# A change to a kernel

A Trainium2 kernel in raw Bass. Each change is traced through the code before it is run; then its result is given, and at the end why.

## The inputs

From the reference program:

~~~python
D_MODEL = 2048
BATCH = 1
SEQ = 256
DEPTH = 1
GRID_W = 64
CTX_LEN = 256
EPS = 1e-6
MLA_HEADS = 8
MLA_NOPE = 128
MLA_ROPE = 64
MLA_V = 128
MLA_Q_RANK = 512
MLA_KV_RANK = 512
MLA_SCALE = (MLA_NOPE + MLA_ROPE) ** -0.5
ROPE_BASE = 10000.0
NA_HEADS = 4
NA_HEAD_DIM = 128
NA_KH = 8
NA_KW = 16
NA_SCALE = NA_HEAD_DIM ** -0.5
FN_GROUPS = 4
FN_CH = 128
MLA_WIDTH = MLA_HEADS * MLA_V
NA_WIDTH = NA_HEADS * NA_HEAD_DIM
FN_WIDTH = FN_GROUPS * FN_CH
MIX_WIDTH = MLA_WIDTH + NA_WIDTH + FN_WIDTH
IN_SPLITS = (MLA_Q_RANK, MLA_KV_RANK, MLA_ROPE, NA_WIDTH, NA_WIDTH, NA_WIDTH, FN_WIDTH)
IN_COLS = sum(IN_SPLITS)
D_FF = 5632
CONV_W = 3
Q_BLOCK = 128
HEAD_DIM = 64
A_Q_HEADS = 16
A_KV_HEADS = 4
A_GROUP = A_Q_HEADS // A_KV_HEADS
WINDOW = 128
B_HEADS = 16
BLOCK = 128
D_FF_2 = ((8 * D_MODEL // 3 + 255) // 256) * 256
A_Q_W = A_Q_HEADS * HEAD_DIM
A_KV_W = A_KV_HEADS * HEAD_DIM
B_W = B_HEADS * HEAD_DIM
IN_WIDTH = sum(IN_SPLITS_2)
_drawn_inputs = setup_inputs
def setup_inputs(seed=0):
    out = dict(first_inputs(seed))
    for name, value in second_inputs(seed + 1).items():
        if name != "x":
            out[name + "_2"] = value
    return out
def setup_inputs(seed=0):
    import zlib
    import numpy as np
    out = dict(_drawn_inputs(seed))
    spreads = {}
    factors = {'g_attn': 7.577,
     'g_ffn': 3.292,
     'g_q': 8.0,
     'g_kv': 8.0,
     'na_rpb': 8.0,
     'conv_b': 4.058,
     'norm_mix_g_2': 5.144,
     'sink_logits_2': 17.777,
     'norm_ffn_g_2': 4.065,
     'norm_final_g_2': 7.653}
    for name, (base, spread) in spreads.items():
        noise = np.random.default_rng([zlib.crc32(name.encode()), seed]).standard_normal(out[name].shape)
        drawn = base * np.exp(spread * noise) if base else spread * noise
        out[name] = __import__('jax').numpy.asarray(drawn.astype(out[name].dtype))
    for name, factor in factors.items():
        out[name] = (out[name] * factor).astype(out[name].dtype)
    return out
~~~

## The kernel

This version passes the check below. Parts that the changes do not touch are left out, as marked.

~~~python
from contextlib import ExitStack
import numpy as np
import concourse.bass as bass
from concourse import mybir
F32 = mybir.dt.float32
F32R = mybir.dt.float32r
ALU = mybir.AluOpType
ACT = mybir.ActivationFunctionType
AX_X = mybir.AxisListType.X
P = 128
D = 2048
T = 256
KT = D // P
FF = 5632
FT = FF // P
R = 4
LEAD = R
CH = 1024
GW = 512
CPG = KT // 2
EPS = 1e-6
BIG = 1e30
MLA_H, NOPE, ROPE, VD, RANK = 8, 128, 64, 128, 512
RT = RANK // P
MLA_SCALE = (NOPE + ROPE) ** -0.5
NA_H, NA_ROWS, GRID_W, NA_KH, NA_KW = 4, 4, 64, 8, 16
NA_SCALE = 128 ** -0.5
FN_G = 4
HEADS = MLA_H + NA_H
# ... lines 30 to 47 left out
BASE = {}
N_CHUNKS = 0
for _s, _g, _n in STAGES:
    BASE[_s] = N_CHUNKS
    N_CHUNKS += _g * _n
N_EXTRA = 4 * D // GW * CPG
EXTRA = {}
# ... lines 55 to 58 left out
for _i in range(len(_pace) + 4):
    if _i >= 10 and _left:
        _spare += _pace[_i - 6] - 1
        _n = min(int(_spare), 3, _left)
        if _n:
            EXTRA[BASE["cq"] + _i] = _n
            _spare -= _n
            _left -= _n
# ... lines 67 to 85 stand in the diff
               ("out", 16), ("up", 88), ("down", 16), ("qa", 8), ("kva", 2), ("qkb", 16),
               ("gates", 32), ("bra", 16), ("brb", 16), ("out2", 16), ("up2", 88), ("down2", 16)):
    SUMS[_s] = N_SUMS
    N_SUMS += _n
# ... lines 90 to 96 left out
for _i, (_s, _n) in enumerate((("x", KT), ("ctx", KT), ("ckv", RT), ("cq", RT),
                               ("ffn", KT), ("fin", KT), ("mix2", KT), ("ffn2", KT), ("fin2", KT))):
    NORM[_s] = (_t, 0, _i, _n)
    _t += 0 if _s == "fin" else _n
def plus(base, it, per):
    return base if it is None else it * per + base
def host_tables():
# ... lines 104 to 132 left out
    col = np.arange(GRID_W)[None, :]
# ... lines 134 to 142 left out
def two_blocks(nc, xT, ctxT, vecs_d, w_mod, w_in, w_uq, w_ukv, rpb, w_fnet, w_out, w_up, w_down,
# ... lines 144 to 146 left out
    with ctx:
        def sem(name):
            return ctx.enter_context(nc.semaphore(name))
        top = [-(-nc.sbuf_base // 32) * 32]
        def place(name, shape, dt=F32, at=None):
            size = 4 * int(np.prod(shape[1:]))
            if at is None:
                at = top[0]
                top[0] += -(-size // 32) * 32
            assert at + size <= nc.sbuf_usable_end, (name, at + size - nc.sbuf_usable_end)
            return nc.alloc_sbuf_tensor_at(name, shape, dt, offset=at), at
        raw, _ = place("raw", [P, R, CH])
        hi, _ = place("hi", [P, R, CH], F32R)
        lo, _ = place("lo", [P, R, CH], F32R)
        x, _ = place("x", [P, KT, T])
        pair, _ = place("pair", [P, KT, 2, T], F32R)
        tmp, tmp_at = place("tmp", [P, 4, T])
        base, _ = place("base", [P, 2 * P + 2])
        ident, ones, pick = base[:, 0:P], base[:, P:2 * P], base[0:4, 2 * P:2 * P + 2]
        vecs, _ = place("vecs", [P, NV])
        mod, _ = place("mod", [P, 2, 6 * KT])
        csil, _ = place("csil", [P, KT, 2])
        csplit, _ = place("csplit", [P, KT, 4], F32R)
        gain, _ = place("gain", [P, 3, KT])
        std, _ = place("std", [P, T])
        rinv, _ = place("rinv", [P, 2, T])
        small, _ = place("small", [P, 8 * 24])
        rope, rope_at = place("rope", [P, 2 * T + P])
        cos, sin, rot = rope[:, 0:T], rope[:, T:2 * T], rope[:, 2 * T:2 * T + P]
        reg = top[0]
        K1 = 1024
        ctxpair, _ = place("ctxpair", [P, KT, 2, T], F32R, reg)
        cq, _ = place("cq", [P, RT, T], at=reg + 32 * K1)
        mrows, _ = place("mrows", [P, 2, GW], at=reg + 32 * K1)
        ckv, _ = place("ckv", [P, RT, 2, T], at=reg + 36 * K1)
        cqn, _ = place("cqn", [P, RT, 2, T], F32R, reg + 44 * K1)
        ckvn, _ = place("ckvn", [P, 2, RT, 2, T], F32R, reg + 52 * K1)
        kre, _ = place("kre", [P, 2, T], at=reg + 68 * K1)
        kro, _ = place("kro", [P, 2, T], at=reg + 70 * K1)
        qn, _ = place("qn", [P, NA_H, T], at=reg + 72 * K1)
        kn, _ = place("kn", [P, NA_H, 2, T], at=reg + 76 * K1)
        vn, _ = place("vn", [P, 4, GW], at=reg + 84 * K1)
        f_sb, _ = place("f_sb", [P, 2, GW], at=reg + 92 * K1)
        ctx_x, _ = place("ctx_x", [P, KT, T], at=reg + 76 * K1)
        dft, _ = place("dft", [P, 4 * T + 2 * P], at=reg)
        wfn, _ = place("wfn", [P, FN_G, P], at=reg + 5 * K1)
        uv, _ = place("uv", [P, FN_G, 2 * T], at=reg + 7 * K1)
        spec, _ = place("spec", [P, FN_G, T], at=reg + 15 * K1)
        knope, _ = place("knope", [P, MLA_H, 2, T], at=reg)
        v_sb, _ = place("v_sb", [P, 4, MLA_H * VD], at=reg + 16 * K1)
        qnope, _ = place("qnope", [P, MLA_H, T], at=reg + 32 * K1)
        qrope, _ = place("qrope", [P, MLA_H // 2, T], at=reg + 40 * K1)
# ... lines 199 to 205 stand in the diff
        gate, _ = place("gate", [P, 4, T], at=reg + 88 * K1)
        val, _ = place("val", [P, 4, T], at=reg + 92 * K1)
        qa, _ = place("qa", [P, PAIRS, T], at=reg)
        ka, _ = place("ka", [P, 2, T], at=reg + 8 * K1)
        va, _ = place("va", [P, 2, A_KV * HD], at=reg + 10 * K1)
        qkb, _ = place("qkb", [P, 2 * PAIRS, T], at=reg + 12 * K1)
        vb, _ = place("vb", [P, 2, B_H * HD], at=reg + 28 * K1)
        gates, _ = place("gates", [P, 2 * KT, T], at=reg + 36 * K1)
        W3 = 3 * P
        sa, _ = place("sa", [P, 2, 2, W3], at=reg + 68 * K1)
        saT, _ = place("saT", [P, 2, 2, W3], at=reg + 74 * K1)
        sp_, _ = place("sp_", [P, 2, 2, W3], at=reg + 80 * K1)
        zb, _ = place("zb", [P, 3, 2, W3], at=reg + 86 * K1)
        lnb, _ = place("lnb", [P, 2, W3], at=tmp_at)
        dist, _ = place("dist", [P, 2 * P], at=tmp_at + 3 * K1)
        stick, _ = place("stick", [P, 4 * P], at=rope_at)
        pair2, _ = place("pair2", [P, KT, 2, T], F32R, reg)
        ps = ctx.enter_context(nc.psum_tensor("ps", [P, 8, 512], F32))
        def vec(name, i=0, n=1, it=None, per=0):
            o = VEC[name][0] + i
            if it is None:
                return vecs[:, o:o + n]
            return vecs[:, bass.ds(it * per + o, n)]
        landed = [sem(f"landed{i}") for i in range(R)]
        s_x, s_ctx, s_vecs, s_tabs = sem("x_landed"), sem("ctx_landed"), sem("vecs_landed"), sem("tabs_landed")
# ... lines 231 to 236 stand in the diff
        sq_ready, sq_used, std_ready, rinv_ready = sem("sq_ready"), sem("sq_used"), sem("std_ready"), sem("rinv_ready")
        scaled, norm_hi, norm_lo = sem("scaled"), sem("norm_hi"), sem("norm_lo")
        zeroed = sem("zeroed")
        turned, rope_mul, roped = sem("turned"), sem("rope_mul"), sem("roped")
        uv_done, uv_copied, spec_done, spec_copied, fn_done = (sem("uv_done"), sem("uv_copied"), sem("spec_done"),
                                                              sem("spec_copied"), sem("fn_done"))
        o_hi, o_lo = sem("o_hi"), sem("o_lo")
        scores, biased, maxed, negmax = sem("scores"), sem("biased"), sem("maxed"), sem("negmax")
        exps, recips, probs = sem("exps"), sem("recips"), sem("probs")
        flipped, flips_copied, mixed = sem("flipped"), sem("flips_copied"), sem("mixed")
        bias_masked = sem("bias_masked")
        resid = sem("resid")
        centre, sides, silu_done, prod = sem("centre"), sem("sides"), sem("silu_done"), sem("prod")
        hid_hi, hid_lo = sem("hid_hi"), sem("hid_lo")
        tmp_read, qb_scaled, gated, merged = (sem("tmp_read"), sem("qb_scaled"),
                                                         sem("gated"), sem("merged"))
        m_hi, m_lo = sem("m_hi"), sem("m_lo")
        sw_scores, sw_biased, sw_max, sw_neg = sem("sw_scores"), sem("sw_biased"), sem("sw_max"), sem("sw_neg")
        sw_exps, sw_sum, sw_probs, sw_flip, sw_flipc = (sem("sw_exps"), sem("sw_sum"), sem("sw_probs"),
                                                       sem("sw_flip"), sem("sw_flipc"))
        sb_z, sb_zb, sb_ln, sb_sp, sb_suffix, sb_d, sb_a = (sem("sb_z"), sem("sb_zb"), sem("sb_ln"), sem("sb_sp"),
                                                           sem("sb_suffix"), sem("sb_d"), sem("sb_a"))
        sb_step = sem("sb_step")
        sq_piece, sq_added, sq_sum, mix_ms, x_between = (sem("sq_piece"), sem("sq_added"), sem("sq_sum"), sem("mix_ms"),
                                                         sem("x_between"))
# ... lines 262 to 267 stand in the diff
            prev = p - R
            if prev >= len(SEQ):
                e.wait_ge(lo_ready, plus(prev - N_EXTRA + 1, it, per))
            elif prev >= 0:
                kind, i = SEQ[prev]
# ... lines 273 to 279 stand in the diff
        def split_view(part, c, k, n):
            return part[:, c % R, 0:k * n].rearrange("p (k n) -> p k n", k=k)
        def pieces(c, *parts):
            r = raw[:, slot(c), :]
            ds = [p[:, c % R, :] for p in parts]
            if BASE["kr"] <= c < BASE["kr"] + 2:
                src = r[:, 0:CH // 2].rearrange("p (k n) -> p k n", n=ROPE)
                ds = [d.rearrange("p (k j n) -> p k j n", j=2, n=ROPE) for d in ds]
                return [[d[:, :, j] for d in ds] + [src] for j in range(2)]
            if BASE["uq"] <= c < BASE["ukv"]:
                n = 2 * 2 * (NOPE + ROPE)
                src = r[:, 0:n].rearrange("p (k m n) -> p k m n", k=2, m=2)
                ds = [d[:, 0:n].rearrange("p (k n) -> p k n", k=2) for d in ds]
                plain = [d[:, :, 0:2 * NOPE].rearrange("p k (m n) -> p k m n", m=2) for d in ds]
                rotary = [d[:, :, 2 * NOPE:].rearrange("p k (m n) -> p k m n", m=2) for d in ds]
                return [plain + [src[:, :, :, 0:NOPE]], rotary + [src[:, :, :, NOPE:]]]
            if BASE["qa"] <= c < BASE["kva"]:
                return [[d[:, k * GW:(k + 1) * GW].rearrange("p (i a d) -> p i a d", i=4, a=2) for d in ds]
                        + [r[:, k * GW:(k + 1) * GW].rearrange("p (a i d) -> p i a d", i=4, a=2)] for k in range(2)]
# ... lines 299 to 305 stand in the diff
                    m = e.activation(h, r, ACT.Copy)
                m.then_inc(hi_ready, 1)
        def split_lo(e, a, b, it=None, per=0):
            for c in range(a, min(b, N_CHUNKS)):
                e.wait_ge(hi_ready, plus(c + 1, it, per))
                for l, h, r in pieces(c, lo, hi):
                    m = e.tensor_tensor(l, r, h.bitcast(F32), ALU.subtract)
# ... lines 313 to 337 stand in the diff
            e.wait_ge(extra_used, 2 * CPG * b)
            for i in range(a, b):
                for m in range(4):
                    col = 4 * (i - a) + m
                    r = e.matmul(ps[:, bank, col:col + 1], late_acc(i)[:, m * P:(m + 1) * P], ones[:, 0:1],
                                 start=True, stop=True)
            r.then_inc(mod_sum, 1)
        def late_bias(e, n, a, b, bank):
            e.wait_ge(mod_sum, n)
            o = 2 * KT + 4 * a
            k = 4 * (b - a)
            e.tensor_tensor(mod[:, 0, o:o + k], ps[:, bank, 0:k], vec("b_mod", o, k), ALU.add).then_inc(late_mod, 1)
        def group(e, c0, n_chunks, kpc, w, jobs, it=None, per=0, need=None):
            for ch in range(n_chunks):
                c = c0 + ch
                e.wait_ge(lo_ready, plus(c + 1, it, per))
                for k in range(kpc):
                    kt = ch * kpc + k
                    if need is not None:
                        need(kt)
                    last = jobs(kt, split_view(hi, c, kpc, w)[:, k], split_view(lo, c, kpc, w)[:, k],
                                kt == 0, kt == n_chunks * kpc - 1)
                last.then_inc(weights_used, 1)
# ... lines 361 to 371 left out
            e.matmul(out, ahi, wlo, start=False, stop=False)
            return e.matmul(out, ahi, whi, start=False, stop=last)
        @block.sync
# ... lines 375 to 386 stand in the diff
                load(e, c, raw_view(c, 2, GW), wm[:, 2 * ch:2 * ch + 2, col:col + GW])
                if c == 6:
                    e.dma_start(x[:], xT.rearrange("(t p) n -> p t n", p=P)).then_inc(s_x, 16)
                if c == 22:
                    e.dma_start(ctx_x[:], ctxT.rearrange("(t p) n -> p t n", p=P)).then_inc(s_ctx, 16)
            def stream(w, stage, col, g=0, it=None, per=0, col_per=0, kts=2, n=GW, chunks=CPG):
                wv = w.rearrange("(t p) n -> p t n", p=P)
                for ch in range(chunks):
# ... lines 395 to 401 stand in the diff
                    stream(w_in, stage, col, kts=8, n=ROPE, chunks=2)
                else:
                    stream(w_in, stage, col)
            for g in range(4):
                stream(w_uq, "uq", g * 384, g, n=384, chunks=2)
            for g in range(4):
                stream(w_ukv, "ukv", g * GW, g, chunks=2)
# ... lines 409 to 417 stand in the diff
            ffn_stream(w_up, w_down, "up", "down")
            for g in range(2):
                stream(w_in2, "qa", g * GW, g)
            stream(w_in2, "kva", 1024)
            with e.Fori(0, 2) as j:
# ... lines 423 to 443 left out
        def _(e):
# ... lines 445 to 453 left out
            for r in range(NA_ROWS):
                a0 = NA_KH - 1 - r
                src = rpb[:, :, a0:a0 + NA_ROWS, :].rearrange("w h a c -> w h (a c)")
                e.dma_start(bias[(r % 2) * GRID_W:(r % 2 + 1) * GRID_W, :, r // 2, :], src).then_inc(s_bias, 16)
# ... lines 458 to 485 left out
        def square(e, n, src, scale=None):
# ... lines 487 to 490 left out
            else:
                e.activation(sq_slot[:, n % 2, 0], src[:, 0], ACT.Square, scale=scale[:, 0:1])
                e.activation(sq_slot[:, n % 2, 1], src[:, 1], ACT.Square, scale=scale[:, 1:2]).then_inc(sq_piece, 1)
        def add_square(e, n, acc, first, apart=1):
            e.wait_ge(sq_piece, n + 1)
            if first:
                e.tensor_copy(acc, sq_slot[:, n % 2]).then_inc(sq_added, 1)
# ... lines 498 to 512 left out
        def inv_rms(e, name, slot=0):
# ... lines 514 to 517 left out
        def norm_scale(e, name, t, src, g, slot=0, out=None):
# ... lines 519 to 560 left out
        SH1, SC1, GT1, SH2, SC2, GT2 = (KT * i for i in range(6))
        def modv(which, off, t, n=1):
# ... lines 563 to 576 left out
        def _(e):
# ... lines 578 to 612 left out
            e.wait_ge(sums_ready, SUMS["ckv"] + 8)
# ... lines 614 to 618 left out
            e.activation(rinv[:].rearrange("p s t -> p (s t)"), ps[:, STAT["ckv"], :], ACT.Sqrt, bias=vec("eps"),
                         scale=1.0 / RANK).then_inc(std_ready, 1)
# ... lines 621 to 641 left out
            for g in range(FN_G):
                e.wait_ge(fn_done, g + 1)
                e.activation(pair[:, HEADS + g, 0, :], ps[:, 4 + g, 0:T], ACT.Copy).then_inc(o_hi, 1)
# ... lines 645 to 650 left out
            for i in range(HEADS + 2):
# ... lines 652 to 660 left out
                if i < HEADS:
                    for t in range(2):
# ... lines 663 to 667 left out
                        e.activation(prob[:, i % 2, t, :], src, ACT.Exp, bias=small[:, 24 + n:25 + n],
                                     scale=MLA_SCALE if i < MLA_H else 1.0,
# ... lines 670 to 676 left out
                for i in range(2):
                    e.wait_ge(resid, RES["out"] + 4 * g + 2 * i + 2)
                    square(e, SQ["ffn"] + 2 * g + i, x[:, 4 * g + 2 * i:4 * g + 2 * i + 2, :])
            root(e, "ffn")
# ... lines 681 to 699 stand in the diff
                            e.activation(gate[:, m, :], tmp[:, m, :], ACT.Silu).then_inc(silu_done, 1)
                    for m in range(4):
# ... lines 702 to 715 stand in the diff
                    square(e, n + 2 * g + i, x[:, 4 * g + 2 * i:4 * g + 2 * i + 2, :])
            def down_splits(stage, norm):
                at = BASE[stage] + LEAD + CPG
                end = BASE[stage] + 4 * (FT // 2) + LEAD
                for g in range(4):
                    e_g = BASE[stage] + (g + 1) * (FT // 2) + LEAD
# ... lines 722 to 727 left out
                    for i in range(2):
                        e.wait_ge(resid, RES[stage] + 4 * g + 2 * i + 2)
# ... lines 730 to 736 left out
            e.activation(std[:], rinv[:, 1, :], ACT.Sqrt, bias=vec("eps")).then_inc(std_ready, 1)
            norm_hi_part(e, "mix2", SRC["mix2"][2])
            for g in range(2):
                for m in range(4):
                    e.wait_ge(sums_ready, SUMS["qa"] + 4 * g + m + 1)
                    e.activation(qa[:, 4 * g + m, :], tmp[:, m, :], ACT.Copy, scale=HD ** -0.5).then_inc(tmp_read, 1)
# ... lines 743 to 753 left out
            e.wait_ge(sums_ready, SUMS["qkb"] + 16)
            e.activation(qkb[:, 0:PAIRS, :], qkb[:, 0:PAIRS, :], ACT.Copy, scale=HD ** -0.5).then_inc(qb_scaled, 1)
# ... lines 756 to 762 left out
            with e.Fori(0, 4) as j:
                for g in range(2):
                    split_hi(e, b + g * CPG, b + (g + 1) * CPG, j, 2 * CPG)
                    for m in range(4):
                        e.wait_ge(sums_ready, plus(SUMS["gates"] + 4 * g + m + 1, j, 8))
                        e.activation(gates[:, bass.ds(j * 8 + 4 * g + m, 1), :].rearrange("p a t -> p (a t)"),
                                     tmp[:, m, :], ACT.Sigmoid).then_inc(tmp_read, 1)
            e.wait_ge(tmp_read, 8 + 2 * KT)
            e.dma_start(dist[:], dist_tab).then_inc(s_dist, 16)
            for i in range(PAIRS + 2):
                if i < PAIRS:
# ... lines 774 to 778 left out
                    e.activation(lnb[:], lnb[:], ACT.Exp, scale=-1.0).then_inc(sb_step, 1)
                    e.wait_ge(sb_step, 2 * i + 2)
                    e.activation(lnb[:], lnb[:], ACT.Ln, bias=1.0).then_inc(sb_ln, 1)
# ... lines 782 to 789 left out
                if i < PAIRS:
# ... lines 791 to 793 left out
                    for h in range(2):
                        for b_ in range(2):
                            q = slice(0, P) if b_ == 0 else slice(P, W3)
                            k = 2 * h + b_
                            e.activation(sa[:, i % 2, h, q], sa[:, i % 2, h, q], ACT.Exp,
                                         bias=small[:, 136 + k:137 + k],
# ... lines 800 to 826 left out
        def _(e):
# ... lines 828 to 941 left out
            for g in range(4):
# ... lines 943 to 945 left out
                e.tensor_tensor(tmp[:, g % 2, :], ps[:, g, 0:T], sin, ALU.mult).then_inc(rope_mul, 1)
                e.tensor_tensor(qrope[:, g, :], qrope[:, g, :], cos, ALU.mult).then_inc(roped, 1)
                e.wait_ge(rope_mul, 3 + g)
                e.wait_ge(roped, 5 + 2 * g)
                e.tensor_tensor(qrope[:, g, :], qrope[:, g, :], tmp[:, g % 2, :], ALU.add).then_inc(roped, 1)
# ... lines 951 to 963 left out
            for i in range(HEADS + 2):
                if i == 1:
                    e.wait_ge(s_bias, 16 * NA_ROWS)
                    e.wait_ge(s_dft, 48)
                    for h in range(NA_H):
                        v = bias[:, h].rearrange("p t (a c) -> p (t a) c", c=GRID_W)
                        mk = tmp[:, 3, 0:GRID_W].unsqueeze(1).to_broadcast([P, 2 * NA_ROWS, GRID_W])
                        e.tensor_tensor(v, v, mk, ALU.add).then_inc(bias_masked, 1)
                if i < HEADS:
                    for t in range(2):
                        n = 2 * i + t
                        e.wait_ge(scores, n + 1)
                        if i >= MLA_H:
# ... lines 977 to 983 left out
                            e.tensor_scalar(pb[:, T:2 * T], bk[:, T:2 * T], NA_SCALE, None, ALU.mult).then_inc(biased, 1)
# ... lines 985 to 990 left out
                        e.tensor_scalar(small[:, 24 + n:25 + n], small[:, n:n + 1],
                                        -(MLA_SCALE if i < MLA_H else 1.0), None, ALU.mult).then_inc(negmax, 1)
# ... lines 993 to 997 left out
                if i < HEADS:
                    for t in range(2):
                        n = 2 * i + t
                        e.wait_ge(exps, n + 1)
                        e.reciprocal(small[:, 72 + n:73 + n], small[:, 48 + n:49 + n]).then_inc(recips, 1)
# ... lines 1003 to 1016 stand in the diff
                    if it is None:
                        xt = x[:, t, :]
                        gv = None if gt is None else modv(0, gt, t)
                    else:
                        xt = x[:, bass.ds(it * per_t + t, 1), :].rearrange("p a t -> p (a t)")
                        gv = None if gt is None else mod[:, 0, bass.ds(it * per_t + gt + t, 1)]
                    e.wait_ge(sums_ready, plus(SUMS[stage] + t + 1, it, per_t))
                    e.scalar_tensor_tensor(out=xt, in0=tmp[:, m, :], scalar=1.0 if gv is None else gv, in1=xt,
                                           op0=ALU.mult, op1=ALU.add).then_inc(resid, 1)
            def onto_x(at, stage, size, gt, end, squared):
                b = BASE[stage]
                for g in range(4):
# ... lines 1029 to 1033 left out
                    for m in range(4):
                        if g:
                            e.wait_ge(resid, RES[stage] + 4 * (g - 1) + m + 1)
# ... lines 1037 to 1041 left out
                    residual(stage, g, gt, tiles=[3])
                    squared(g)
                return at
            def squared(name):
                def add(g):
# ... lines 1047 to 1082 stand in the diff
                    for m in range(4):
                        sum_out(m, tmp[:, m, :])
                        if conv and m:
                            taps(0, gate, m - 1)
                        c = b + LEAD + CPG + 2 * m
# ... lines 1088 to 1098 stand in the diff
                        if m == 3:
                            hidden_low(0)
                        c = b + LEAD + 2 * CPG + 2 * m
                        split_lo(e, c, c + 2, j, 2 * CPG)
# ... lines 1103 to 1108 stand in the diff
                    add_square(e, SQ["fin"] + 4 * g + i, sq_acc[:, i % 2], g == 0 and i < 2, 2)
            ffn("up", "down", 0, True, GT2, squared_twice)
            inv_rms(e, "fin")
            e.tensor_tensor(rinv[:, 1, :], rinv[:, 0, :], rinv[:, 0, :], ALU.mult).then_inc(mix_ms, 1)
            e.wait_ge(mix_ms, 1)
            e.wait_ge(sq_sum, 6)
            e.scalar_tensor_tensor(out=rinv[:, 1, :], in0=ps[:, STAT["mix2"], 0:T], scalar=1.0 / D, in1=rinv[:, 1, :],
                                   op0=ALU.mult, op1=ALU.mult).then_inc(mix_ms, 1)
            def block1_out(t):
                e.scalar_tensor_tensor(out=x[:, t, :], in0=x[:, t, :], scalar=vec("g_final", t), in1=rinv[:, 0, :],
                                       op0=ALU.mult, op1=ALU.mult).then_inc(x_between, 1)
# ... lines 1120 to 1148 left out
            with e.Fori(0, 2) as j:
                for g in range(2):
                    split_lo(e, b + LEAD + g * CPG, b + LEAD + (g + 1) * CPG, j, 2 * CPG)
                    e.wait_ge(weights_used, plus(b + (g + 1) * CPG, j, 2 * CPG))
# ... lines 1153 to 1158 left out
            with e.Fori(0, 4) as j:
                for g in range(2):
                    split_lo(e, b + LEAD + g * CPG, b + LEAD + (g + 1) * CPG, j, 2 * CPG)
                    e.wait_ge(weights_used, plus(b + (g + 1) * CPG, j, 2 * CPG))
                    e.wait_ge(tmp_read, plus(8 + 4 * g, j, 8))
                    for m in range(4):
                        sum_out(4 * g + m, tmp[:, m, :])
            e.wait_ge(tmp_read, 8 + 2 * KT)
            e.wait_ge(s_dist, 16)
            e.wait_ge(s_stick, 16)
            for i in range(PAIRS + 2):
                if i < PAIRS:
# ... lines 1171 to 1173 left out
                    for h in range(2):
                        s = -SLOPES[2 * i + h]
                        o = sa[:, i % 2, h]
                        e.scalar_tensor_tensor(out=o[:, 0:P], in0=dist[:, P:2 * P], scalar=s, in1=ps[:, h, 0:P],
                                               op0=ALU.mult, op1=ALU.add).then_inc(sw_biased, 1)
                        e.scalar_tensor_tensor(out=o[:, P:W3], in0=dist[:], scalar=s, in1=ps[:, h, P:W3],
                                               op0=ALU.mult, op1=ALU.add).then_inc(sw_biased, 1)
# ... lines 1181 to 1184 left out
                    e.tensor_tensor(zb[:, i % 3], ps[:, 2:4, 0:W3], mk, ALU.add).then_inc(sb_zb, 1)
# ... lines 1186 to 1256 left out
        def _(e):
# ... lines 1258 to 1282 left out
            def wide(banks, acts, n=4):
                def jobs(kt, whi, wlo, first, last):
                    for m in range(n):
                        for bk, act in zip(banks, acts):
                            r = features(e, bk + m, whi[:, m * P:(m + 1) * P], wlo[:, m * P:(m + 1) * P], act(kt),
                                         first, last)
                    return r
                return jobs
            def px(kt):
# ... lines 1292 to 1368 left out
            for g in range(4):
                if g:
                    e.wait_ge(sums_ready, SUMS["ukv"] + 4 * g)
# ... lines 1372 to 1383 left out
            e.wait_ge(sums_ready, SUMS["ukv"] + 16)
            e.wait_ge(rows_copied, ROWS["ukv"] + 16)
            def out_chunks(a, b):
                jobs = wide([0], [px])
                for c in range(a, b):
                    e.wait_ge(lo_ready, BASE["out"] + c + 1)
                    e.wait_ge(o_lo, FN_G + min(2 * c + 2, HEADS) if c < HEADS // 2 else FN_G + HEADS)
# ... lines 1391 to 1395 left out
            for i in range(HEADS + 2):
                if i == HEADS:
                    e.wait_ge(biased, 2 * 2 * NA_H)
                    e.wait_ge(exps, 2 * HEADS - 2 * NA_H)
# ... lines 1400 to 1439 left out
            e.wait_ge(o_lo, FN_G + HEADS)
            e.wait_ge(late_mod, 2)
            for g in range(1, 4):
                if g >= 2:
# ... lines 1444 to 1459 stand in the diff
                    for g in range(2):
                        e.wait_ge(sums_ready, plus(SUMS[s_down] - 4 + 4 * g, j, 8))
                        group(e, BASE[s_down] + g * FT // 2, FT // 2, 2, GW,
                              wide([4 * g], [lambda kt: hid[:, kt]]), j, FT, need=hidden)
                e.wait_ge(sums_ready, SUMS[s_down] + 16)
# ... lines 1465 to 1469 left out
            e.wait_ge(sums_ready, SUMS["qa"] + 4)
# ... lines 1471 to 1478 left out
            e.wait_ge(sums_ready, SUMS["kva"] + 2)
            with e.Fori(0, 2) as j:
                for g in range(2):
                    e.wait_ge(sums_ready, plus(SUMS["qkb"] - 4 + 4 * g, j, 8))
                    group(e, BASE["qkb"] + g * CPG, CPG, 2, GW, wide([4 - 4 * g], [px]), j, 2 * CPG)
            e.wait_ge(sums_ready, SUMS["qkb"] + 16)
# ... lines 1485 to 1491 left out
            with e.Fori(0, 4) as j:
                for g in range(2):
                    e.wait_ge(sums_ready, plus(SUMS["gates"] - 4 + 4 * g, j, 8))
                    group(e, BASE["gates"] + g * CPG, CPG, 2, GW, wide([4 * g], [px]), j, 2 * CPG)
            e.wait_ge(sums_ready, SUMS["gates"] + 32)
# ... lines 1497 to 1508 left out
            for i in range(PAIRS + 2):
# ... lines 1510 to 1559 left out
                if i >= 2:
# ... lines 1561 to 1563 left out
                    for br in range(2):
# ... lines 1565 to 1570 left out
                        for h in range(2):
# ... lines 1572 to 1575 left out
                            hv = hq // 4 if br == 0 else hq
# ... lines 1577 to 1599 left out
def toeplitz(rpb):
    wide = np.zeros(rpb.shape[:2] + (2 * GRID_W - 1,), rpb.dtype)
# ... lines 1602 to 1649 left out
~~~

## The check

Each version is built for the chip and then run in the instruction-level simulator with its race detector on. The run must end, and the outputs must be finite and agree with the reference within bounds. A version can fail by a data race, a semaphore race, a deadlock, NaN or inf, wrong values, a read of memory that it has not written, or a refusal by the build. The simulator fills memory that was never written with NaN and refuses most reads of bytes that still belong to an earlier tile.

## Change 1, to the kernel above

~~~diff
--- before.py
+++ after.py
@@ -67,19 +67,30 @@
 assert _left == 0, _left
 for _i in range(CPG):
     EXTRA[BASE["ukv"] + CPG // 2 + _i] = 2
-ATT_EXTRA = 24
-for _i in range(R, 28):
-    EXTRA[BASE["out"] + _i] = 1
-IN_X = 13
+for _i in range(16):
+    EXTRA[BASE["out"] + 5 + _i * 3 // 2] = 1
+IN_X = 10
+TURN = 2 * CPG
+UP_X = 8
+for _j in range(UP_X):
+    for _i in (2, 5, 8, 11):
+        EXTRA[BASE["up"] + _j * TURN + _i] = 1
+IN_TURN = 4
+X_END = BASE["up"] + UP_X * TURN
 SEQ = []
-for _c in range(BASE["up"]):
+for _c in range(X_END):
     SEQ.append(("weights", _c))
-    for _ in range(EXTRA.get(_c, 0) + (ATT_EXTRA if _c == BASE["out"] + R - 1 else 0)):
+    for _ in range(EXTRA.get(_c, 0)):
         SEQ.append(("extra", sum(q[0] == "extra" for q in SEQ)))
-assert SEQ[-1][0] == "weights" and len(SEQ) == BASE["up"] + N_EXTRA and N_EXTRA % R == 0
+assert all(q[0] == "weights" for q in SEQ[-R:]) and len(SEQ) == X_END + N_EXTRA and N_EXTRA % R == 0
 POS = {q: i for i, q in enumerate(SEQ)}
 def position(c):
-    return POS[("weights", c)] if c < BASE["up"] else c + N_EXTRA
+    return POS[("weights", c)] if c < X_END else c + N_EXTRA
+def loads_per(c, per):
+    return per + IN_TURN if BASE["up"] <= c < X_END else per
+def extra_tile(i):
+    n = 12 * CPG
+    return (i // CPG, i % CPG) if i < n else (12 + (i - n) % 4, (i - n) // 4)
 SUMS = {}
 N_SUMS = 0
 for _s, _n in (("cq", 4), ("ckv", 8), ("kr", 2), ("qn", 4), ("kn", 8), ("uq", 12), ("ukv", 16),
@@ -199,7 +210,7 @@
         prob, _ = place("prob", [P, 2, 2, 2 * T], at=reg + 44 * K1)
         probT, _ = place("probT", [P, 2, 4, T], at=reg + 52 * K1)
         bias, _ = place("bias", [P, NA_H, 2, T], at=reg + 60 * K1)
-        late, _ = place("late", [P, 4, GW], at=reg + 80 * K1)
+        late, _ = place("late", [P, 6, GW], at=reg + 76 * K1)
         hid, _ = place("hid", [P, FT, 2, T], F32R, reg)
         sq_acc, _ = place("sq_acc", [P, 2, 2, T], at=reg + 88 * K1)
         sq_slot, _ = place("sq_slot", [P, 2, 2, T], at=reg + 92 * K1)
@@ -231,6 +242,7 @@
         s_dft, s_bias, s_stick, s_dist = sem("dft_landed"), sem("bias_landed"), sem("stick_landed"), sem("dist_landed")
         mod_rows, mod_turned, hi_ready, lo_ready, weights_used = sem("mod_rows"), sem("mod_turned"), sem("hi_ready"), sem("lo_ready"), sem("weights_used")
         sums_ready, rows_copied = sem("sums_ready"), sem("rows_copied")
+        late_zero = sem("late_zero")
         csplit_hi, csplit_lo = sem("csplit_hi"), sem("csplit_lo")
         extra_used, mod_sum, late_mod, x_again = sem("extra_used"), sem("mod_sum"), sem("late_mod"), sem("x_again")
         silu_c, mod_ready, gain_ready = sem("silu_c"), sem("mod_ready"), sem("gain_ready")
@@ -262,6 +274,20 @@
         mixed2, o2_hi, o2_lo = sem("mixed2"), sem("o2_hi"), sem("o2_lo")
         stored = sem("stored")
         block = ctx.enter_context(nc.Block())
+        def hid_tile(j, j0, m):
+            if j is None:
+                return hid[:, 4 * j0 + m]
+            return hid[:, bass.ds(j * 4 + (4 * j0 + m), 1), :, :].rearrange("p a s t -> p (a s) t")
+        def for_turns(e, stage, turn):
+            if stage == "up":
+                with e.Fori(0, UP_X - 1) as j:
+                    turn(j, 0)
+                turn(None, UP_X - 1)
+                with e.Fori(0, 11 - UP_X) as j:
+                    turn(j, UP_X)
+            else:
+                with e.Fori(0, 11) as j:
+                    turn(j, 0)
         def slot(c):
             return position(c) % R
         def load(e, p, dst, src, it=None, per=0):
@@ -273,7 +299,7 @@
                 if kind == "weights":
                     e.wait_ge(lo_ready, plus(i + 1, it, per))
                 else:
-                    e.wait_ge(extra_used, 2 * (i + 1))
+                    e.wait_ge(extra_used, plus(2 * (i + 1), it, 2 * IN_TURN))
             e.dma_start(dst, src).then_inc(landed[p % R], 16)
         def raw_view(p, k, n):
             return raw[:, p % R, 0:k * n].rearrange("p (k n) -> p k n", k=k)
@@ -299,7 +325,7 @@
             return [ds + [r]]
         def split_hi(e, a, b, it=None, per=0):
             for c in range(a, min(b, N_CHUNKS)):
-                e.wait_ge(landed[slot(c)], plus(16 * (position(c) // R + 1), it, 16 * per // R))
+                e.wait_ge(landed[slot(c)], plus(16 * (position(c) // R + 1), it, 16 * loads_per(c, per) // R))
                 if c >= R:
                     e.wait_ge(weights_used, plus(c - R + 1, it, per))
                 for h, r in pieces(c, hi):
@@ -313,25 +339,28 @@
                 m.then_inc(lo_ready, 1)
                 if EXTRA.get(c, 0):
                     i = SEQ[position(c) + 1][1]
-                    accumulate(e, i, i + EXTRA[c])
-        def late_acc(i):
-            if i < IN_X:
-                return x[:, 2 * (i % 8):2 * (i % 8) + 2, :].rearrange("p a t -> p (a t)")
-            return late[:, i - IN_X, :]
-        def accumulate(e, a, b):
+                    accumulate(e, i, i + EXTRA[c], it)
+        def late_acc(g):
+            if g < IN_X:
+                return x[:, 2 * (g % 8):2 * (g % 8) + 2, :].rearrange("p a t -> p (a t)")
+            return late[:, g - 12 if g >= 12 else 4 + g - IN_X, :]
+        def accumulate(e, a, b, it=None):
             for i in range(a, b):
                 p = POS[("extra", i)]
-                e.wait_ge(landed[p % R], 16 * (p // R + 1))
-                acc = late_acc(i // CPG)
+                e.wait_ge(landed[p % R], plus(16 * (p // R + 1), it, 16 * (TURN + IN_TURN) // R))
+                g, ch = extra_tile(i)
+                acc = late_acc(g)
                 for k in range(2):
-                    kt = 2 * (i % CPG) + k
-                    w, c = raw_view(p, 2, GW)[:, k, :], csil[:, kt, 0:1]
-                    if kt == 0:
-                        if 8 <= i // CPG < IN_X:
+                    kt = 2 * ch + k
+                    w = raw_view(p, 2, GW)[:, k, :]
+                    c = csil[:, kt, 0:1] if it is None else \
+                        csil[:, bass.ds(it * 2 + kt, 1), 0:1].rearrange("p a b -> p (a b)")
+                    if kt == 0 and g < 12:
+                        if 8 <= g < IN_X:
                             e.wait_ge(mod_sum, 1)
                         e.tensor_scalar(acc, w, c, None, ALU.mult).then_inc(extra_used, 1)
                     else:
-                        e.wait_ge(extra_used, 2 * i + k)
+                        e.wait_ge(extra_used, plus(2 * i + k if g < 12 or k else 2 * i - 6, it, 2 * IN_TURN))
                         e.scalar_tensor_tensor(out=acc, in0=w, scalar=c, in1=acc, op0=ALU.mult, op1=ALU.add)\
                             .then_inc(extra_used, 1)
         def late_sums(e, a, b, bank):
@@ -375,12 +404,14 @@
         def _(e):
             e.dma_start(vecs[:], vecs_d).then_inc(s_vecs, 16)
             wm = w_mod.rearrange("(t p) n -> p t n", p=P)
-            def extras(p):
+            def extras(p, it=None):
                 while p + 1 < len(SEQ) and SEQ[p + 1][0] == "extra":
                     p += 1
                     i = SEQ[p][1]
-                    ch, col = i % CPG, 2 * D + i // CPG * GW
-                    load(e, p, raw_view(p, 2, GW), wm[:, 2 * ch:2 * ch + 2, col:col + GW])
+                    g, ch = extra_tile(i)
+                    col = 2 * D + g * GW
+                    rows = slice(2 * ch, 2 * ch + 2) if it is None else bass.ds(it * 2 + 2 * ch, 2)
+                    load(e, p, raw_view(p, 2, GW), wm[:, rows, col:col + GW], it)
             for c in range(8 * CPG):
                 g, ch = c // CPG, c % CPG
                 col = (D + g * GW) % (2 * D)
@@ -395,7 +426,7 @@
                     p = position(BASE[stage] + g * chunks + ch)
                     cols = slice(col, col + n) if it is None else bass.ds(it * col_per + col, n)
                     load(e, p, raw_view(p, kts, n), wv[:, kts * ch:kts * (ch + 1), cols], it, per)
-                    extras(p)
+                    extras(p, it)
             for stage, col in (("cq", 0), ("ckv", 512), ("kr", 1024), ("qn", 1088), ("kn", 1600), ("vn", 2112),
                                ("f", 2624)):
                 if stage == "kr":
@@ -409,9 +440,10 @@
             for g in range(4):
                 stream(w_out, "out", g * GW, g)
             def ffn_stream(up, down, s_up, s_down):
-                with e.Fori(0, 11) as j:
-                    stream(up, s_up, 0, 0, j, 2 * CPG, GW)
-                    stream(up, s_up, FF, 1, j, 2 * CPG, GW)
+                def turn(j, j0):
+                    stream(up, s_up, j0 * GW, 2 * j0, j, TURN, GW)
+                    stream(up, s_up, FF + j0 * GW, 2 * j0 + 1, j, TURN, GW)
+                for_turns(e, s_up, turn)
                 with e.Fori(0, 2) as j:
                     for g in range(2):
                         stream(down, s_down, g * GW, g, j, FT, 2 * GW, chunks=FT // 2)
@@ -681,19 +713,20 @@
             norm_hi_part(e, "ffn", SRC["ffn"][2], SRC["ffn"][3])
             def ffn(s_up, s_down, n_ffn, conv):
                 b = BASE[s_up]
-                with e.Fori(0, 11) as j:
+                def turn(j, j0):
+                    b = BASE[s_up] + TURN * j0
                     def centre_tap(group, buf, m):
                         e.activation(buf[:, m, :], tmp[:, m, :], ACT.Identity,
-                                     bias=vec("conv_b", FT * group + m, 1, j, 4),
-                                     scale=vec("conv_w", 2 * FT + FT * group + m, 1, j, 4)).then_inc(centre, 1)
+                                     bias=vec("conv_b", FT * group + m + 4 * j0, 1, j, 4),
+                                     scale=vec("conv_w", 2 * FT + FT * group + m + 4 * j0, 1, j, 4)).then_inc(centre, 1)
                     def hidden(m):
-                        e.wait_ge(prod, plus(44 * n_ffn + m + 1, j, 4))
-                        e.activation(hid[:, bass.ds(j * 4 + m, 1), 0, :].rearrange("p a t -> p (a t)"), val[:, m, :],
+                        e.wait_ge(prod, plus(44 * n_ffn + m + 1 + 4 * j0, j, 4))
+                        e.activation(hid_tile(j, j0, m)[:, 0, :], val[:, m, :],
                                      ACT.Copy).then_inc(hid_hi, 1)
                     for m in range(4):
                         c = b + LEAD + CPG + 2 * m
                         split_hi(e, c, c + 2, j, 2 * CPG)
-                        e.wait_ge(sums_ready, plus(SUMS[s_up] + m + 1, j, 8))
+                        e.wait_ge(sums_ready, plus(SUMS[s_up] + m + 1 + 8 * j0, j, 8))
                         if conv:
                             centre_tap(0, gate, m)
                         else:
@@ -702,14 +735,15 @@
                         c = b + LEAD + 2 * CPG + 2 * m
                         split_hi(e, c, c + 2, j, 2 * CPG)
                         if conv:
-                            e.wait_ge(sides, plus(2 * m + 2, j, 16))
+                            e.wait_ge(sides, plus(2 * m + 2 + 16 * j0, j, 16))
                             e.activation(gate[:, m, :], gate[:, m, :], ACT.Silu).then_inc(silu_done, 1)
-                            e.wait_ge(sums_ready, plus(SUMS[s_up] + 4 + m + 1, j, 8))
+                            e.wait_ge(sums_ready, plus(SUMS[s_up] + 4 + m + 1 + 8 * j0, j, 8))
                             centre_tap(1, val, m)
                         if m >= 2:
                             hidden(m - 2)
                     hidden(2)
                     hidden(3)
+                for_turns(e, s_up, turn)
             def resid_squares(stage, g, n):
                 for i in range(2):
                     e.wait_ge(resid, RES[stage] + 4 * g + 2 * i + 2)
@@ -1003,14 +1037,7 @@
                         e.wait_ge(recips, n + 1)
                         pb = prob[:, i % 2, t, :]
                         e.tensor_scalar(pb, pb, small[:, 72 + n:73 + n], None, ALU.mult).then_inc(probs, 1)
-                if i < HEADS:
-                    a = IN_X * CPG - ATT_EXTRA + 2 * i
-                    accumulate(e, a, a + 2)
             late_bias(e, 2, 8, IN_X, 4)
-            e.wait_ge(late_mod, 2)
-            e.scalar_tensor_tensor(out=gain[:, 2, :], in0=mod[:, 0, SC2:SC2 + KT], scalar=1.0,
-                                   in1=vec("g_ffn", 0, KT), op0=ALU.add, op1=ALU.mult).then_inc(gain_ready, 1)
-            e.wait_ge(gain_ready, 3)
             def residual(stage, g, gt, it=None, per_t=0, tiles=range(4)):
                 for m in tiles:
                     t = 4 * g + m
@@ -1047,36 +1074,42 @@
                     for i in range(2):
                         add_square(e, SQ[name] + 2 * g + i, sq_acc[:, 0], g == 0 and i == 0)
                 return add
+            e.memset(late[:, 0:4, :], 0.0).then_inc(late_zero, 1)
+            e.wait_ge(late_zero, 1)
             at = onto_x(at, "out", CPG, GT1, BASE["up"] + LEAD, squared("ffn"))
-            late_bias(e, 3, IN_X, 16, 2)
+            late_bias(e, 3, IN_X, 12, 2)
             e.wait_ge(late_mod, 3)
+            e.scalar_tensor_tensor(out=gain[:, 2, :], in0=mod[:, 0, SC2:SC2 + KT], scalar=1.0,
+                                   in1=vec("g_ffn", 0, KT), op0=ALU.add, op1=ALU.mult).then_inc(gain_ready, 1)
+            e.wait_ge(gain_ready, 3)
             inv_rms(e, "ffn")
             norm_apply(e, "ffn", *SRC["ffn"])
             def ffn(s_up, s_down, n_ffn, conv, gt, then):
-                b, u = BASE[s_up], SUMS[s_up]
-                with e.Fori(0, 11) as j:
+                u = SUMS[s_up]
+                def turn(j, j0):
+                    b = BASE[s_up] + TURN * j0
                     def taps(group, buf, m):
-                        e.wait_ge(centre, plus(4 * group + m + 1, j, 8))
+                        e.wait_ge(centre, plus(4 * group + m + 1 + 8 * j0, j, 8))
                         e.scalar_tensor_tensor(out=buf[:, m, 1:T], in0=tmp[:, m, 0:T - 1],
-                                               scalar=vec("conv_w", FT * group + m, 1, j, 4),
+                                               scalar=vec("conv_w", FT * group + m + 4 * j0, 1, j, 4),
                                                in1=buf[:, m, 1:T], op0=ALU.mult, op1=ALU.add).then_inc(sides, 1)
-                        e.wait_ge(sides, plus(8 * group + 2 * m + 1, j, 16))
+                        e.wait_ge(sides, plus(8 * group + 2 * m + 1 + 16 * j0, j, 16))
                         e.scalar_tensor_tensor(out=buf[:, m, 0:T - 1], in0=tmp[:, m, 1:T],
-                                               scalar=vec("conv_w", 4 * FT + FT * group + m, 1, j, 4),
+                                               scalar=vec("conv_w", 4 * FT + FT * group + m + 4 * j0, 1, j, 4),
                                                in1=buf[:, m, 0:T - 1], op0=ALU.mult, op1=ALU.add)\
                             .then_inc(sides, 1)
                     def product(m):
                         if conv:
                             taps(1, val, m)
-                            e.wait_ge(sides, plus(8 + 2 * m + 2, j, 16))
-                            e.wait_ge(silu_done, plus(m + 1, j, 4))
+                            e.wait_ge(sides, plus(8 + 2 * m + 2 + 16 * j0, j, 16))
+                            e.wait_ge(silu_done, plus(m + 1 + 4 * j0, j, 4))
                         else:
-                            e.wait_ge(sums_ready, plus(u + 4 + m + 1, j, 8))
+                            e.wait_ge(sums_ready, plus(u + 4 + m + 1 + 8 * j0, j, 8))
                         e.tensor_tensor(val[:, m, :], val[:, m, :] if conv else tmp[:, m, :], gate[:, m, :],
                                         ALU.mult).then_inc(prod, 1)
                     def hidden_low(m):
-                        e.wait_ge(hid_hi, plus(44 * n_ffn + m + 1, j, 4))
-                        hv = hid[:, bass.ds(j * 4 + m, 1), :, :].rearrange("p a s t -> p (a s) t")
+                        e.wait_ge(hid_hi, plus(44 * n_ffn + m + 1 + 4 * j0, j, 4))
+                        hv = hid_tile(j, j0, m)
                         e.tensor_tensor(hv[:, 1, :], val[:, m, :], hv[:, 0, :].bitcast(F32), ALU.subtract)\
                             .then_inc(hid_lo, 1)
                     e.wait_ge(weights_used, plus(b + CPG, j, 2 * CPG))
@@ -1088,11 +1121,13 @@
                         split_lo(e, c, c + 2, j, 2 * CPG)
                     if conv:
                         taps(0, gate, 3)
-                        e.wait_ge(sides, plus(8, j, 16))
+                        e.wait_ge(sides, plus(8 + 16 * j0, j, 16))
                     e.wait_ge(weights_used, plus(b + 2 * CPG, j, 2 * CPG))
+                    if conv and j is None:
+                        late_bias(e, 4, 12, 16, 0)
                     for m in range(4):
                         if not conv:
-                            e.wait_ge(silu_done, plus(44 * n_ffn + m + 1, j, 4))
+                            e.wait_ge(silu_done, plus(44 * n_ffn + m + 1 + 4 * j0, j, 4))
                         sum_out(4 + m, tmp[:, m, :])
                         if m:
                             product(m - 1)
@@ -1103,6 +1138,7 @@
                     product(3)
                     for m in (1, 2, 3):
                         hidden_low(m)
+                for_turns(e, s_up, turn)
                 onto_x(BASE[s_down] + LEAD + CPG, s_down, FT // 2, gt, BASE[s_down] + 4 * (FT // 2) + LEAD, then)
             def squared_twice(g):
                 for i in range(4):
@@ -1444,16 +1480,20 @@
                     e.wait_ge(sums_ready, SUMS["out"] + 4 * (g - 1))
                 group(e, BASE["out"] + g * CPG, CPG, 2, GW, wide([4 * (g % 2)], [px]))
             e.wait_ge(sums_ready, SUMS["out"] + 12)
-            late_sums(e, IN_X, 16, 2)
+            late_sums(e, IN_X, 12, 2)
             sum_squares(e, 28, sq_acc[:, 0], STAT["ffn"])
             e.wait_ge(late_mod, 3)
             def ffn(s_up, s_down, n_ffn, name, stat_no):
                 e.wait_ge(std_ready, stat_no)
-                with e.Fori(0, 11) as j:
+                def turn(j, j0):
                     for g in range(2):
-                        e.wait_ge(sums_ready, plus(SUMS[s_up] - 4 + 4 * g, j, 8))
-                        group(e, BASE[s_up] + g * CPG, CPG, 2, GW, wide([4 * g], [px]), j, 2 * CPG,
+                        e.wait_ge(sums_ready, plus(SUMS[s_up] - 4 + 4 * g + 8 * j0, j, 8))
+                        group(e, BASE[s_up] + (2 * j0 + g) * CPG, CPG, 2, GW, wide([4 * g], [px]), j, TURN,
                               need=normed(name))
+                    if s_up == "up" and j is None:
+                        late_sums(e, 12, 16, 0)
+                        e.wait_ge(late_mod, 4)
+                for_turns(e, s_up, turn)
                 def hidden(kt):
                     e.wait_ge(hid_lo, 44 * n_ffn + kt + 1)
                 with e.Fori(0, 2) as j:
~~~

### Trace

1. Diff in order.
- Constants: `ATT_EXTRA` goes, `IN_X` is 10, extras sit behind 16 out chunks and behind offsets 2, 5, 8, 11 of eight up turns; `X_END`, `loads_per`, `extra_tile` are new.
- `late` grows from 4 to 6 slots at reg+76K; `late_zero` is new.
- `hid_tile`, `for_turns`: the up loop splits into 7 trips, one static turn, 3 trips.
- `load`, `split_hi`, `accumulate`: iteration terms for `extra_used` and `landed`.
- Sync queue: `extras(p, it)` with dynamic `rows`.
- ScalarE, VectorE, TensorE: `turn(j, j0)` offsets; attention accumulates removed; `late_bias` 3 covers g 10..11, and a fourth one uses bank 0.

2. Do the counts close? `CPG` = 8, `N_EXTRA` = 128. The old code had 24+24 extras keyed from `BASE["out"]`, 16 from `BASE["ukv"]`, and therefore 64 keyed from `BASE["cq"]`. New: 64+16+16+32 = 128. The out offsets `5 + _i * 3 // 2` are 5, 6, 8, 9 ... 26, 27, all distinct. The last four entries are up offsets 12..15 of turn 7, all weights. The asserts hold.

3. Which accumulators? Extras 80..95 are g 10, 11, in `late[4]`, `late[5]` (84K..88K, over `vn`). Extras 96..127 are g 12..15, in `late[0..3]` (76K..84K, over `kn`). `kn` is dead once VectorE has waited `scores` for 24. Extra 80 comes with out+5. The split that carries it appears to be in `onto_x`, after `late_bias(e, 2, 8, IN_X, 4)`; the lines fixing `at` are left out, so the `vn` order is not decided here.

4. Is `late[0..3]` written before it is added to? `e.memset(late[:, 0:4, :], 0.0)` and `e.wait_ge(late_zero, 1)` stand before `onto_x`, and so before extra 96 at up+2. The k=0 wait `2 * i - 6` equals the count after extra i-4, the last writer of the same tile. That is right.

5. Does `hid` hit `late`? `hid` tile t is at reg+2K·t, so tiles 38..43 cover 76K..88K, first written in turn 9. `late_sums(e, 12, 16, 0)` is in turn 7, and TensorE waits `late_mod` 4 before turn 8. Ordered.

6. Bank 0 in turn 7: is `sum_out(0)` finished before `late_sums` writes columns 0..15? Group g=1 needs lo_ready for b+16. VectorE splits b+14, b+15 at m=1, after `taps(0, gate, 0)` waited `centre`, which ScalarE raised after waiting the first `sums_ready`. The chain closes. `late_bias` 4 waits `mod_sum` 4; the 256 it needs from `extra_used` is complete after trip 6. No cycle appears.

7. Modulation columns: g 8..11 are SC2 (64..79), and the gain now comes after `late_mod` 3. g 12..15 are GT2 (80..95). Down residuals read them after later `weights_used` waits, which follow TensorE's wait for `late_mod` 4. Closed.

8. Consumer counts in the loop: a turn is 20 loads, 5 per slot, so `landed` rises 80. `loads_per` gives 16·20//4 = 80, and `accumulate` uses the same. Trips 0..6 with j0 = 0 touch c from up+12 to up+27+96 = up+123, below `X_END`. The static turn covers up+124..up+139, and the last three trips advance 16. These agree.

9. Producer side. The order of one turn is w0 w1 w2 e w3 w4 w5 e w6 w7 w8 e w9 w10 w11 e w12 w13 w14 w15, indices 0..19. Each load must wait for the entry four earlier. Weights call `load(..., it, per)` with per = 16: index 0 waits for the preceding w12, index 1 for w13, index 2 for w14. Those are right.

10. Are extras as well guarded? The call is `load(e, p, raw_view(p, 2, GW), wm[:, rows, col:col + GW], it)`. No `per` is given, and the signature is `load(e, p, dst, src, it=None, per=0)`. The extras at indices 7, 11, 15 have an extra four earlier, and that branch uses `plus(2 * (i + 1), it, 2 * IN_TURN)`, independent of `per`. Good for those three.

11. The extra at index 3 has index -1 four earlier: in `SEQ` that is ("weights", out+31). It waits `plus(i + 1, it, per)` = it·0 + BASE["up"]. Trip 0: lo_ready ≥ up, correct. Trip 1: the previous occupant of the slot is up+15, which needs lo_ready ≥ up+16, yet the wait still asks for up. Trip 6 needs up+96 and again asks for up.

12. Does an earlier wait on the sync queue cover it? The load just before, w2 of trip 1, waits (out+30)+1+16 = up+15: chunk up+14 is split, up+15 is not. The preceding waits are lower. The last `extra_used` wait was for the previous turn's index 11. Nothing asks for up+16 before the extra is issued. The following w3 load is behind it.

13. Effect: once the low split of up+14 finishes, the sync queue issues w2 and then the extra into the raw slot that holds up+15. VectorE's `e.tensor_tensor(l, r, h.bitcast(F32), ALU.subtract)` for up+15 reads that slot afterwards, and ScalarE's high copy, or even the earlier DMA, is not ordered by this wait either. The Trainium skill's page "DMA: Bandwidth & Descriptors" says a completion semaphore is the ordering available and that sharing a queue does not order DMAs. So the write is unordered with the read, on every trip from 1 to 6.

14. Side effect: the same slot's `landed` semaphore can have two DMAs in flight, a semaphore race as well. It springs from the same missing wait; the raw overlap with VectorE's read is its most direct form.

15. Ranking: attention-tail placement of `late_sums` 2 is undecided by printed lines. The stale lo_ready wait is visible and is not closed by any other line. The forecast is a data race on `raw` in the second up trip, with a semaphore race on `landed` as the nearest alternative label.

Verdict before the run: it fails with a data race (chance of passing: 5 in 100).

### Result

The version failed with a data race.

~~~text
RaceCondition: Single-core race (core 0)
WRITE(raw_49) without proper synchronization with prior op READ(raw_49) which is Activation instruction #381, but this WRITE is only synchronized with Activation instructions through #380. The current op is SDMA packets on HWDGE queue of SP (qSPDynamicHW) engines 0,1,2,3,4,5,6,7,8,9,10,11,12,13,14,15 (#284 on engine 0).
Prior Instruction I-3432 : ACT Activation wait:S[weights_used]>=R[Activation_tmp_3429] out=[dt.float32r@hi_50_set+1024:[[4096, 128], [1, 1024]]] in=[dt.float32@raw_49_set+1024:[[4096, 128], [1, 1024]], 0, 1, 0] func=ActivationFunctionType.Copy  update:S[hi_ready]++1
Current Instruction I-667 :  SP DMACopy out=[dt.float32@raw_49_set+1024:[[4096, 128], [512, 2], [1, 512]], R64[SP_bcreg0_lo:SP_bcreg0_hi]] in=[dt.float32@in_w_mod_set:R[SP_tmp_665][[12288, 128], [1572864, 2], [1, 512]], R64[SP_bcreg0_lo:SP_bcreg0_hi]] queue=qSPDynamicHW mode=Copy oob_is_err=True cce_op=AluOpType.bypass single_packet=False ant_dge_precooked=True  update:S[landed1]+=16
~~~

## Trying a fix

Step 11 found this fault. The dynamic `in_w_mod_set` DMA writes slot 1 of `raw_49` and raises `landed1`. Without `per`, its `lo_ready` wait reaches only Activation #380, likely the high copy of up+14, while #381 likely reads up+15 there. Passing `TURN` to the extra's load supplies the missing iteration term.

~~~diff
--- before.py
+++ after.py
@@ -412,5 +412,5 @@
                     col = 2 * D + g * GW
                     rows = slice(2 * ch, 2 * ch + 2) if it is None else bass.ds(it * 2 + 2 * ch, 2)
-                    load(e, p, raw_view(p, 2, GW), wm[:, rows, col:col + GW], it)
+                    load(e, p, raw_view(p, 2, GW), wm[:, rows, col:col + GW], it, TURN)
             for c in range(8 * CPG):
                 g, ch = c // CPG, c % CPG
~~~

The first extra of trip `it` now waits for `lo_ready` at up plus 16 times `it`, which covers both reads of its slot's last weights chunk. The other three wait on `extra_used` and do not change, and `plus` ignores the new argument in the static turn. The splits up to up+15 need no later load, so no cycle arises. The main risk is a fault in the later turns, the `late_sums` handoff or the second block, none of which the stopped run is known to have reached. Chance of passing: 85 in 100.

The patched version passed the check.

The pass bears out the cause for the check; the patched version was not run on a chip. The patch cures the fault: before each looped turn's first extra is issued, the sync queue waits for the low split of the chunk that still fills its slot. It gives up only the unsafe early issue of that load and of those behind it, and keeps the whole change. One sentence before the patch needs correction: without `per`, the extra's own `lo_ready` wait asks only for `BASE["up"]`. In trip 1 it is the wait of the w2 load just before it on the sync queue, for up+15, that reaches the high copy of up+14.

## Why change 1 failed

The rule that decides the case comes from the code: a raw slot is rewritten only after the entry four places earlier is consumed, and in a hardware loop that wait has to advance with the trip, unless an earlier wait on the sync queue already covers it. VectorE raises `lo_ready` only after `hi_ready`, so one wait covers both readers. Before the change no extra stood in a hardware loop: `it` was None for each, and `plus` then ignores `per`. A chip could be harmed, depending on timing: the DMA page gives only semaphores as ordering, so the splits could read `w_mod` data (not run).

The trace in hindsight. The forecast was right, by the true cause. Steps 10 to 12 decided it. Step 12 is false in "The last `extra_used` wait was for the previous turn's index 11": w15 at index 19 waits for the extra at index 15; the conclusion stands. Step 14 calls VectorE's read the "most direct form"; the message reports the Activation read, which step 13 also listed. The semaphore race of step 14 has the same stale wait as its source, and the check does not report one in the patched version. Step 3 left the `vn` order undecided because lines are left out; the patched version's pass, with those lines unchanged, settles it for the check only.

To carry over. When extra loads are moved into a hardware loop of a slot ring, check each load's wait for every kind of previous occupant in the second trip, and that both the iteration and its stride reach the helper that has a default of 0.
